# A change to a kernel

A Trainium2 kernel in Tile for eight cores. Each change is traced through the code before it is run; then its result is given, and at the end why.

## The inputs

From the reference program:

~~~python
D_MODEL = 1024
BATCH = 1
SEQ = 2048
DEPTH = 1
CHUNK = 64
D_MIX = D_MODEL
HEAD_DIM = 64
N_HEADS_A = 8
N_HEADS_B = 8
D_A = N_HEADS_A * HEAD_DIM
D_B = N_HEADS_B * HEAD_DIM
SG_BLOCK = 128
Q_BLOCK = 128
D_FF = 2816
CONV_W = 3
EPS = 1e-6
D_IN = 2 * D_A + 3 * D_B + N_HEADS_B
kernel_name = "hymba_gmlp_fox_convffn"
_drawn_inputs = setup_float32
def setup_float32(seed: int = 0) -> dict:
    key = jax.random.key(0)
    ks = jax.random.split(key, 14)
    L = DEPTH
    nrm = jax.random.normal
    return {
        "x": nrm(ks[0], (BATCH, SEQ, D_MODEL), jnp.float32),
        "norm_mix_g": 1.0 + 0.02 * nrm(ks[1], (L, D_MODEL), jnp.float32),
        "w_in": nrm(ks[2], (L, D_MODEL, D_IN), jnp.float32) * D_MODEL ** -0.5,
        "f_bias": 3.0 + 0.5 * nrm(ks[3], (L, N_HEADS_B), jnp.float32),
        "sg_ln_g": 1.0 + 0.02 * nrm(ks[4], (L, N_HEADS_A, HEAD_DIM), jnp.float32),
        "sg_w": nrm(ks[5], (L, N_HEADS_A, SG_BLOCK, SG_BLOCK), jnp.float32) * SG_BLOCK ** -0.5,
        "sg_b": 1.0 + 0.1 * nrm(ks[6], (L, N_HEADS_A, SG_BLOCK), jnp.float32),
        "w_out": nrm(ks[7], (L, D_MIX, D_MODEL), jnp.float32) * D_MIX ** -0.5,
        "norm_ffn_g": 1.0 + 0.02 * nrm(ks[8], (L, D_MODEL), jnp.float32),
        "w_up": nrm(ks[9], (L, D_MODEL, 2 * D_FF), jnp.float32) * D_MODEL ** -0.5,
        "w_conv": nrm(ks[10], (L, CONV_W, 2 * D_FF), jnp.float32) * CONV_W ** -0.5,
        "b_conv": 0.02 * nrm(ks[11], (L, 2 * D_FF), jnp.float32),
        "w_down": nrm(ks[12], (L, D_FF, D_MODEL), jnp.float32) * D_FF ** -0.5,
        "norm_final_g": 1.0 + 0.02 * nrm(ks[13], (D_MODEL,), jnp.float32),
    }
def setup_float32(seed=0):
    import zlib
    import numpy as np
    out = dict(_drawn_inputs(seed))
    spreads = {}
    factors = {'norm_mix_g': 3.347,
     'sg_ln_g': 7.966,
     'norm_ffn_g': 12.255,
     'b_conv': 24.799,
     'norm_final_g': 20.645,
     'sg_b': 2.865}
    for name, (base, spread) in spreads.items():
        noise = np.random.default_rng([zlib.crc32(name.encode()), seed]).standard_normal(out[name].shape)
        drawn = base * np.exp(spread * noise) if base else spread * noise
        out[name] = __import__('jax').numpy.asarray(drawn.astype(out[name].dtype))
    for name, factor in factors.items():
        out[name] = (out[name] * factor).astype(out[name].dtype)
    return out
def setup_inputs():
    return {k: jnp.asarray(v).astype(jnp.bfloat16) for k, v in setup_float32(0).items()}
~~~

## The kernel

This version passes the check below. Parts that the changes do not touch are left out, as marked.

~~~python
import numpy as np
import concourse.bass as bass
from concourse import mybir
from concourse.kernels.custom_comms.operand import get_peer_info
from concourse.libnrt import PhysicalAddress, logical_to_physical_core_id
BF = mybir.dt.bfloat16
F32 = mybir.dt.float32
AF = mybir.ActivationFunctionType
ALU = mybir.AluOpType
AX = mybir.AxisListType
NEG = -1.0e30
EPS = 1e-6
GROUPS = [list(range(8))]
NJ = 22
HC = 24
def input_shard_spec():
    return {"x": (None, ("core_a", "core_b", "hbm"), None)}
def kernel(tc, ins, outs):
    ET = mybir.EngineType
    with tc.manual_schedule(engines={ET.PE, ET.Activation, ET.DVE, ET.SP}):
        _kernel(tc, ins, outs)
def _kernel(tc, ins, outs):
    nc = tc.nc
    out = outs[0]
    V, S, P, T = nc.vector, nc.scalar, nc.gpsimd, nc.tensor
    SYNC = mybir.DependencyInfo(mybir.DependencyClass.Sync, mybir.DependencyReason.DATA)
    def gate(dma, on):
        tc.add_manual_dep(dma.ins, on.ins.name, SYNC, reason="pace the weight loads")
    cpool_cm = tc.sbuf_pool(name="const", bufs=1)
    cpool = cpool_cm.__enter__()
    big_cm = tc.sbuf_pool(name="big", bufs=1)
    big = big_cm.__enter__()
    WO, LATE, X2 = 45056, 45056 + 16384, 45056 + 16384 + 24576
    xs = cpool.tile([128, 2, 1024], BF, name="xs")
    ident = cpool.tile([128, 128], BF, name="ident")
    mask_ts = cpool.tile([128, 128], BF, name="mask_ts")
    mask_st = cpool.tile([128, 128], BF, name="mask_st")
    w_out = big.tile([128, 8, 1024], BF, name="w_out", offset=WO)
    o_last = big.tile([128, 4, 7, 256], BF, name="o_last", offset=WO)
    w_up = [cpool.tile([128, 8, 2, 256], BF, name=f"w_up{c}") for c in range(8)]
    w_up += [big.tile([128, 8, 2, 256], BF, name=f"w_up{c}", offset=LATE + 8192 * (c - 8)) for c in range(8, 11)]
    x2 = big.tile([128, 2, 1024], F32, name="x2", offset=X2)
    prm_a = cpool.tile([128, 24], F32, name="prm_a")
    prm_b = cpool.tile([128, 88], F32, name="prm_b")
    prm_c = cpool.tile([128, 88], F32, name="prm_c")
    gfin = cpool.tile([128, 1024], BF, name="gfin")
    eps = cpool.tile([128, 1], F32, name="eps")
    mhalf = cpool.tile([128, 1], F32, name="mhalf")
    hm = [[cpool.tile([128, 4, 130], BF, name=f"hm{m}{h}") for h in range(2)] for m in range(2)]
    halo_s = cpool.tile([128, 16], BF, name="halo_s")
    halo_r = cpool.tile([128, 9, 16], BF, name="halo_r")
    w_vf = big.tile([128, 8, 520], BF, name="w_vf", offset=0)
    w_qk = [big.tile([128, 8, 512], BF, name=f"w_qk{w}", offset=8320 + 8192 * w) for w in range(2)]
    w_ua = [big.tile([128, 8, 512], BF, name=f"w_ua{w}", offset=8320 + 16384 + 8192 * w) for w in range(2)]
    PT = [big.tile([128, n * 512], BF, name=f"PT{n}", offset=o)
          for n, o in ((1, 31744), (2, 29696), (3, 26624), (4, 35840), (5, 21504), (6, 15360), (7, 8192), (8, 0))]
    w_dn = [big.tile([128, 2, 1024], BF, name=f"w_dn{c}", offset=4096 * c) for c in range(11)]
    r8 = lambda ap: ap.rearrange("(k p) -> k p", p=128)
    prm_in_a = cpool.tile([24, 128], BF, name="prm_in_a")
    fb = cpool.tile([128, 8], BF, name="fb")
    nc.scalar.dma_start(out=prm_in_a[0:8, :], in_=r8(ins["norm_mix_g"][0]))
    nc.scalar.dma_start(out=fb[:], in_=ins["f_bias"][0].partition_broadcast(128))
    for m in range(2):
        nc.sync.dma_start(out=xs[:, m, :], in_=ins["x"][0, m * 128:(m + 1) * 128, :])
    w_in = ins["w_in"][0].rearrange("(k p) c -> p k c", p=128)
    for h in range(2):
        nc.sync.dma_start(out=w_vf[:, 4 * h:4 * h + 4, :], in_=w_in[:, 4 * h:4 * h + 4, 2048:2568])
    for w in range(2):
        nc.sync.dma_start(out=w_qk[w][:], in_=w_in[:, :, 1024 + 512 * w:1536 + 512 * w])
    for w in (1, 0):
        nc.sync.dma_start(out=w_ua[w][:], in_=w_in[:, :, 512 * w:512 * w + 512])
    pp_cm = tc.psum_pool(name="ps", bufs=1)
    pp = pp_cm.__enter__()
    turn = {"n": 0, "A": 0, "B": 0, "mod": 3}
    def bank(b, name, dt=F32, n=1):
        turn["n"] += 1
        return pp.tile([128, (512 if dt == F32 else 1024) * n], dt, name=f"{name}_{turn['n']}", offset=2048 * b)
    with tc.sbuf_pool(name="st1", bufs=1) as sp:
        def ps_1(name, dt=F32):
            turn["A"] += 1
            return bank((turn["A"] - 1) % turn["mod"], name, dt)
        def ps_2(name, dt=F32):
            turn["B"] += 1
            return bank(3 + 2 * ((turn["B"] - 1) % 2), name, dt, 2)
        def ps_t(name, dt=F32):
            return bank(7, name, dt)
        prm_in_b = sp.tile([88, 128], BF, name="prm_in_b")
        prm_in_c = sp.tile([88, 128], BF, name="prm_in_c")
        sel = sp.tile([128, 2], F32, name="sel")
        ones = sp.tile([128, 128], F32, name="ones")
        negtri = sp.tile([128, 128], F32, name="negtri")
        negone = sp.tile([128, 128], F32, name="negone")
        lng = big.tile([128, 512], BF, name="lng", offset=LATE + 20544)
        sgw = big.tile([128, 8, 128], BF, name="sgw", offset=LATE + 21568)
        S.preload_act_table_set("natural_log_exp_and_others")
        warm = sp.tile([128, 512], BF, name="warm")
        V.memset(ones[:], 1.0)
        V.memset(warm[:], 0.0)
        V.memset(negone[:], -1.0)
        V.memset(eps[:], EPS)
        sel_np = np.zeros((128, 2), np.float32)
        for r0, nr in ((0, 24), (64, 3)):
            sel_np[r0:r0 + nr, 0] = -1.0 * (np.arange(nr) % 3 >= 1)
            sel_np[r0:r0 + nr, 1] = -1.0 * (np.arange(nr) % 3 == 2)
        P.dma_start(out=sel[:], in_=nc.inline_tensor(sel_np, name="sel_tab")[:, :])
        P.affine_select(out=ident[:], in_=ones[:], pattern=[[-1, 128]], compare_op=ALU.is_equal, fill=0.0, base=0,
                        channel_multiplier=1)
        P.affine_select(out=negtri[:], in_=negone[:], pattern=[[1, 128]], compare_op=ALU.is_ge, fill=0.0, base=0,
                        channel_multiplier=-1)
        wps0 = ps_t("warm_ps")
        def warm_up(n):
            for _ in range(n):
                T.matmul(wps0[:, 0:512], lhsT=warm[:, 0:128], rhs=warm[:], start=True, stop=True)
        warm_up(9)
        nc.sync.dma_start(out=lng[:], in_=ins["sg_ln_g"][0].rearrange("h d -> (h d)").partition_broadcast(128))
        nc.sync.dma_start(out=prm_in_b[0:44, :], in_=r8(ins["w_conv"][0, 0]))
        nc.sync.dma_start(out=prm_in_b[44:88, :], in_=r8(ins["w_conv"][0, 1]))
        nc.sync.dma_start(out=prm_in_c[0:44, :], in_=r8(ins["w_conv"][0, 2]))
        nc.sync.dma_start(out=prm_in_c[44:88, :], in_=r8(ins["b_conv"][0]))
        qT = big.tile([128, 2048], BF, name="qT", offset=LATE)
        kT = big.tile([128, 2048], BF, name="kT", offset=LATE + 4096)
        vr = big.tile([128, 16, 65], BF, name="vr", offset=LATE + 8192)
        q_snd = big.tile([64, 8, 256], BF, name="q_snd", offset=LATE + 10272)
        k_snd = big.tile([64, 8, 256], BF, name="k_snd", offset=LATE + 14368)
        c_snd = sp.tile([24, 256], BF, name="c_snd")
        v_snd = big.tile([128, 8, 2, 65], BF, name="v_snd", offset=LATE + 18464)
        pair = lambda x: float(np.array([x * 0x10001], np.uint32).view(np.float32)[0])
        one2, mone2 = pair(0x3F80), pair(0xBF80)
        P.memset(kT[64:128, :].bitcast(F32), 0.0)
# ... lines 130 to 133 left out
        zeros = sp.tile([128, 128], BF, name="zeros")
# ... lines 135 to 137 left out
        P.affine_select(out=mask_ts[:], in_=zeros[:], pattern=[[-1, 128]], compare_op=ALU.is_ge, fill=NEG, base=0,
                        channel_multiplier=1)
        P.affine_select(out=mask_st[:], in_=zeros[:], pattern=[[1, 128]], compare_op=ALU.is_ge, fill=NEG, base=0,
                        channel_multiplier=-1)
        P.dma_start(out=sgw[:], in_=ins["sg_w"][0].rearrange("h t s -> t h s"))
        P.dma_start(out=prm_in_a[8:16, :], in_=r8(ins["norm_ffn_g"][0]))
        P.dma_start(out=prm_in_a[16:24, :], in_=ins["sg_b"][0])
        junk = sp.tile([128, 1024], BF, name="junk")
        ss = sp.tile([128, 2], F32, name="ss")
        rs = sp.tile([128, 2], F32, name="rs")
        xn = sp.tile([128, 2, 1024], BF, name="xn")
        hT = sp.tile([128, 8, 256], BF, name="hT")
        tpa = ps_1("tpa", BF)
        T.transpose(tpa[:, 0:8], prm_in_a[0:8, :], ident[0:8, 0:8])
        ssb = sp.tile([128, 2], F32, name="ssb")
        def squares(m):
            S.activation(out=junk[:, 0:512], in_=xs[:, m, 0:512], func=AF.Square, accum_out=ss[:, m:m + 1])
            V.tensor_tensor_reduce(out=xn[:, m, 512:1024], in0=xs[:, m, 512:1024], in1=xs[:, m, 512:1024], scale=1.0 / 1024,
                                   scalar=EPS, op0=ALU.mult, op1=ALU.add, accum_out=ssb[:, m:m + 1])
        def rstd(m):
            S.activation(out=rs[:, m:m + 1], in_=ss[:, m:m + 1], func=AF.Ln, bias=ssb[:, m:m + 1], scale=1.0 / 1024)
            S.activation(out=rs[:, m:m + 1], in_=rs[:, m:m + 1], func=AF.Exp, scale=-0.5)
        tps = []
        def turned(m):
            tps.append(ps_2("tpx", BF))
            for k in range(8):
                T.transpose(tps[m][:, k * 128:(k + 1) * 128], xn[:, m, k * 128:(k + 1) * 128], ident[:])
        def to_hT(m, h):
            V.tensor_tensor(
                out=hT[:, 4 * h:4 * h + 4, m * 128:m * 128 + 128],
                in0=tps[m][:, 512 * h:512 * h + 512].rearrange("p (k t) -> p k t", k=4),
                in1=prm_a[:, 4 * h:4 * h + 4].unsqueeze(2).to_broadcast([128, 4, 128]),
                op=ALU.mult,
            )
        squares(0)
        rstd(0)
        squares(1)
        V.tensor_scalar(out=xn[:, 0, :], in0=xs[:, 0, :], scalar1=rs[:, 0:1], scalar2=None, op0=ALU.mult)
        V.tensor_copy(out=prm_a[:, 0:8], in_=tpa[:, 0:8])
        turned(0)
        rstd(1)
        S.activation(out=xn[:, 1, :], in_=xs[:, 1, :], func=AF.Copy, scale=rs[:, 1:2])
        warm_up(3)
        to_hT(0, 0)
        to_hT(0, 1)
        ls = sp.tile([128, 2, 8], F32, name="ls")
        fa = sp.tile([128, 2, 8], F32, name="fa")
        fe = sp.tile([128, 2, 8], F32, name="fe")
        fps = ps_1("fps")
        vps = ps_2("vps")
        for m in range(2):
            for k in range(8):
                T.matmul(vps[:, m * 512:(m + 1) * 512], lhsT=hT[:, k, m * 128:(m + 1) * 128], rhs=w_vf[:, k, 0:512],
                         start=(k == 0), stop=(k == 7))
                if m == 0 and k == 3:
                    turned(1)
                    to_hT(1, 0)
                    for x in range(4, 8):
                        S.activation(out=hT[:, x, 128:256], in_=tps[1][:, x * 128:(x + 1) * 128], func=AF.Copy,
                                     scale=prm_a[:, x:x + 1])
            for k in range(8):
                T.matmul(fps[:, m * 8:m * 8 + 8], lhsT=hT[:, k, m * 128:(m + 1) * 128], rhs=w_vf[:, k, 512:520],
                         start=(k == 0), stop=(k == 7))
        V.tensor_tensor(out=fa[:], in0=fps[:, 0:16].rearrange("p (m h) -> p m h", m=2),
                        in1=fb[:].unsqueeze(1).to_broadcast([128, 2, 8]), op=ALU.add)
        S.activation(out=fe[:], in_=fa[:], func=AF.Abs)
        S.activation(out=fe[:], in_=fe[:], func=AF.Exp, scale=-1.0)
        S.activation(out=fe[:], in_=fe[:], func=AF.Ln, bias=1.0)
        V.scalar_tensor_tensor(out=ls[:], in0=fa[:], scalar=0.0, in1=fe[:], op0=ALU.min, op1=ALU.subtract)
        ls3 = sp.tile([128, 2, 8, 3], F32, name="ls3")
# ... lines 208 to 215 left out
        ch = sp.tile([24, 256], BF, name="ch")
        cm = sp.tile([24, 256], BF, name="cm")
        r1 = sp.tile([24, 256], F32, name="r1")
        def decay():
            cps = ps_1("cps")
            l0 = ls3[:, 0].rearrange("p h a -> p (h a)")
            l1 = ls3[:, 1].rearrange("p h a -> p (h a)")
            T.matmul(cps[0:24, 0:128], lhsT=l0, rhs=negtri[:], start=True, stop=True)
            T.matmul(cps[0:24, 128:256], lhsT=l0, rhs=negone[:], start=True, stop=False)
            T.matmul(cps[0:24, 128:256], lhsT=l1, rhs=negtri[:], start=False, stop=True)
            V.tensor_copy(out=ch[:], in_=cps[0:24, 0:256])
            V.scalar_tensor_tensor(out=r1[:], in0=ch[:], scalar=sel[0:24, 0:1], in1=cps[0:24, 0:256], op0=ALU.mult, op1=ALU.add)
            V.tensor_copy(out=cm[:], in_=r1[:])
            V.scalar_tensor_tensor(out=c_snd[:], in0=cm[:], scalar=sel[0:24, 1:2], in1=r1[:], op0=ALU.mult, op1=ALU.add)
# ... lines 230 to 247 left out
        with tc.collective(replica_groups=GROUPS, shared_outs=[qT[0:64, :], kT[0:64, :], kT[67:70, :], vr[:]], sems=3) as cc:
# ... lines 249 to 256 left out
            n += cc.remote_dma_broadcast_einops(
                kT[0:64, :].rearrange("p (r t) -> p r t", r=8), k_snd[:], remote_sem=s_qk, rearrange="R p S f -> S p R f")
            cc.wait_inc(s_c, n_c, acquire=[kT[67:70, :]])
            cc.wait_inc(s_qk, n, acquire=[qT[0:64, :], kT[0:64, :]])
            cc.wait_inc(s_v, nv, acquire=[vr[:]])
        nmz = sp.tile([128, 16, 98], BF, name="nmz")
        P.memset(nmz[:].rearrange("p i c -> p (i c)").bitcast(F32), 0.0)
        u = sp.tile([128, 2, 512], BF, name="u")
        va = big.tile([128, 2, 512], F32, name="va", offset=X2)
        cen = big.tile([128, 2, 512], F32, name="cen", offset=X2 + 4096)
        vn = sp.tile([128, 2, 512], BF, name="vn")
        ua_ps = {}
        def ua(half, dst, m, k0=0, k1=8):
            if k0 == 0:
                ua_ps[half, m] = ps_2("uaps")
            ps = ua_ps[half, m]
            for k in range(k0, k1):
                T.matmul(ps[:, 0:512], lhsT=hT[:, k, m * 128:(m + 1) * 128], rhs=w_ua[half][:, k, :],
                         start=(k == 0), stop=(k == 7))
            if k1 == 8:
                S.activation(out=dst[:, m, :], in_=ps[:, 0:512], func=AF.Gelu)
        hv = lambda t: t[:].rearrange("p m (h d) -> p (m h) d", d=64)
        mu = sp.tile([128, 16], F32, name="mu")
        var = sp.tile([128, 16], F32, name="var")
        wT = sp.tile([128, 8, 128], BF, name="wT")
        pre = sp.tile([128, 8], F32, name="pre")
        tot = sp.tile([128, 8], F32, name="tot")
        selr = sp.tile([128, 128], F32, name="selr")
        oh = sp.tile([128, 8], BF, name="oh")
        om = sp.tile([128, 8], BF, name="om")
        o1 = sp.tile([128, 8], F32, name="o1")
        ol2 = sp.tile([128, 8, 2], BF, name="ol2")
# ... lines 289 to 306 left out
        part = big.tile([128, 16, 32], F32, name="part", offset=33792)
        def head_sums(dst):
            src, w = hv(va), 32
            while w > 1:
                P.tensor_tensor(out=part[:, :, 0:w], in0=src[:, :, 0:w], in1=src[:, :, w:2 * w], op=ALU.add)
                src, w = part, w // 2
            P.tensor_tensor(out=dst[:], in0=part[:, :, 0], in1=part[:, :, 1], op=ALU.add)
# ... lines 314 to 316 left out
        def sg_cen():
            head_sums(mu)
            P.tensor_scalar(out=mu[:], in0=mu[:], scalar1=1.0 / 64, scalar2=None, op0=ALU.mult)
            P.tensor_tensor(out=hv(cen), in0=hv(va), in1=mu[:].unsqueeze(2).to_broadcast([128, 16, 64]), op=ALU.subtract)
        def sg_sq():
            P.tensor_tensor(out=va[:], in0=cen[:], in1=cen[:], op=ALU.mult)
        def sg_gain(x):
            m, c = x // 2, slice(256 * (x % 2), 256 * (x % 2) + 256)
            P.tensor_tensor(out=cen[:, m, c], in0=cen[:, m, c], in1=lng[:, c], op=ALU.mult)
        def sg_var():
            head_sums(var)
        def sg_vn():
            S.activation(out=var[:], in_=var[:], func=AF.Ln, bias=eps[:], scale=1.0 / 64)
            S.activation(out=var[:], in_=var[:], func=AF.Exp, scale=-0.5)
            P.tensor_tensor(out=hv(vn), in0=hv(cen), in1=var[:].unsqueeze(2).to_broadcast([128, 16, 64]), op=ALU.mult)
        def sg_wT():
            tpw = ps_1("tpw", BF)
            for h in range(8):
                T.transpose(tpw[:, h * 128:(h + 1) * 128], sgw[:, h, :], ident[:])
            V.tensor_copy(out=wT[:].rearrange("p h t -> p (h t)"), in_=tpw[:])
            P.memset(wT[64:128, :, 0:64], 0.0)
        def conv_prm():
            tpb = ps_1("tpb", BF)
            T.transpose(tpb[:, 0:88], prm_in_b[:], ident[0:88, 0:88])
            T.transpose(tpb[:, 128:216], prm_in_c[:], ident[0:88, 0:88])
            T.transpose(tpb[:, 256:280], prm_in_a[:], ident[0:24, 0:24])
            V.tensor_copy(out=prm_a[:, 8:24], in_=tpb[:, 264:280])
            V.tensor_copy(out=prm_b[:], in_=tpb[:, 0:88])
            V.tensor_copy(out=prm_c[:], in_=tpb[:, 128:216])
        o_snd = sp.tile([128, 16, 64], BF, name="o_snd")
        reduces = []
        pm_of, ov_of, rec_of, p2_of = {}, {}, {}, {}
        def p1_chunk(g, i, b0, b1):
            if g not in pm_of:
                pm_of[g] = sp.tile([128, 2, 4], F32, name="pm", tag="pm", bufs=3)
            ps = ps_1("p1")
            n = (b1 - b0) * 128
            diag = b1 == i + 1
            T.matmul(ps[:, 0:n], lhsT=qT[:, i * 128:(i + 1) * 128], rhs=kT[:, b0 * 128:b1 * 128], start=True, stop=not diag)
            if diag:
                T.matmul(ps[:, n - 128:n], lhsT=ident[:], rhs=mask_ts[:], start=False, stop=True)
            r = V.tensor_reduce(out=pm_of[g][:, i % 2, b0 // 4:b0 // 4 + 1], in_=ps[:, 0:n], axis=AX.X, op=ALU.max)
            reduces.append((n, r))
        def p1_max(g):
            V.tensor_reduce(out=nmz[:, 2 * g:2 * g + 2, 96], in_=pm_of[g][:, :, 0:g // 2 + 1], axis=AX.X, op=ALU.max)
        def rowmax(g):
            tr = ps_1("tr")
            for il in range(2):
                T.matmul(tr[0:97, il * 128:il * 128 + 128], lhsT=nmz[:, 2 * g + il, 0:97], rhs=ident[:], start=True, stop=True)
            V.tensor_copy(out=qT[96:97, g * 256:(g + 1) * 256], in_=tr[96:97, 0:256])
# ... lines 367 to 386 left out
        def pv_part(g, il, b0, b1):
            pt = PT[g]
            if g not in ov_of:
                ov_of[g] = bank(7 if in_t(g) else 2, "ov")
                if g == 3:
                    turn["mod"] = 2
            ov = ov_of[g]
            i = 2 * g + il
            for b in range(b0, b1):
                o0 = b * 256 + (il * 128 if b < 2 * g + 1 else 0)
                T.matmul(ov[:, il * 65:il * 65 + 65], lhsT=pt[:, o0:o0 + 128], rhs=vr[:, b, :], start=(b == 0), stop=(b == i))
        def pv_rec(g):
            rec_of[g] = sp.tile([128, 2], F32, name="rec", tag="rec", bufs=2)
            V.reciprocal(out=rec_of[g][:], in_=ov_of[g][:, 0:130].rearrange("p (i d) -> p i d", i=2)[:, :, 64])
        def pv_norm(g):
            V.tensor_tensor(out=o_snd[:, 2 * g:2 * g + 2, :],
                            in0=ov_of[g][:, 0:130].rearrange("p (i d) -> p i d", i=2)[:, :, 0:64],
                            in1=rec_of[g][:].unsqueeze(2).to_broadcast([128, 2, 64]), op=ALU.mult)
        def attention(extra):
# ... lines 406 to 414 left out
            INF = 1e12
# ... lines 416 to 418 left out
            while p1 or p2 or pv:
# ... lines 420 to 480 left out
                        def mix(t, x):
                            nonlocal pe, dve
                            extra["mix", x]()
                            mixed.append(x)
                            pe = max(pe, t) + (270 if x < 2 else 540)
                            dve = max(dve, pe + hop) + (1100 if x < 2 else 700)
                            if x < 2:
                                later.append((dve + (hop if x else -500), lambda t: mix(t, x + 1)))
# ... lines 489 to 510 left out
                else:
# ... lines 512 to 517 left out
                    if not left(pv, g):
                        def rec(t, g=g):
                            nonlocal dve
                            pv_rec(g)
                            dve = max(dve, t) + 77
                            later.append((dve + hop, lambda t, g=g: norm(t, g)))
                        def norm(t, g):
                            nonlocal dve
                            pv_norm(g)
                            dve = max(dve, t) + 205
                            normed[g] = dve + hop
                        later.append((pe + hop, rec))
            while later:
                it = min(later, key=lambda x: x[0])
                later.remove(it)
                it[1](it[0])
            for f in fill:
                f()
        outa = sp.tile([128, 2, 512], BF, name="outa")
        mix_s = sp.tile([128, 2, 4, 128], BF, name="mix_s")
        mix_o = [sp.tile([128, 4, 128], BF, name=f"mix_o{m}") for m in range(2)]
        wps = {}
        def proj(m, nn, k0, k1):
            c = slice(nn * 512, nn * 512 + 512)
            for k in range(k0, k1):
                T.matmul(wps[m, nn][:], lhsT=mix_s[:, m, k, :] if k < 4 else mix_o[m][:, k - 4, :], rhs=w_out[:, k, c],
                         start=False, stop=(k == 7))
        def pre(m, nn, k):
            if k < 0:
                if (m, nn) == (1, 0):
                    load_early()
                wps[m, nn] = bank((3, 0)[m] + nn, "wps")
                T.matmul(wps[m, nn][:], lhsT=ident[:], rhs=xs[:, m, nn * 512:nn * 512 + 512], start=True, stop=False)
            else:
                proj(m, nn, k, k + 1)
        def sg_mix(hh):
            mx = ps_1("mx")
            for h in range(4):
                T.matmul(mx[:, h * 128:(h + 1) * 128], lhsT=wT[:, 4 * hh + h, :],
                         rhs=vn[:, :, 64 * (4 * hh + h):64 * (4 * hh + h) + 64], start=True, stop=True)
            for h4 in range(4):
                h = 4 * hh + h4
                V.scalar_tensor_tensor(
                    out=outa[:, :, 64 * h:64 * h + 64], in0=mx[:, h4 * 128:(h4 + 1) * 128].rearrange("p (m d) -> p m d", m=2),
                    scalar=prm_a[:, 16 + h:17 + h], in1=u[:, :, 64 * h:64 * h + 64], op0=ALU.add, op1=ALU.mult)
        def sg_out():
            tp = ps_1("tpo", BF)
            for m in range(2):
                for k in range(4):
                    T.transpose(tp[:, m * 512 + k * 128:m * 512 + (k + 1) * 128], outa[:, m, k * 128:(k + 1) * 128], ident[:])
            for m in range(2):
                V.tensor_copy(out=mix_s[:, m].rearrange("p k t -> p (k t)"), in_=tp[:, m * 512:m * 512 + 512])
        def ex(f, pe_cost, act_cost, dve_cost=0):
            f()
            return pe_cost, act_cost, dve_cost
        def u_part(x):
            ua(0, u, x // 4, 2 * (x % 4), 2 * (x % 4) + 2)
            if x == 7:
                S.preload_act_table_set("natural_log_exp_and_others")
        extra = {(7, 7 - x): lambda x=x: ex(lambda: u_part(x), 530, (0, 0, 0, 478, 0, 0, 0, 478 + 1283)[x]) for x in range(8)}
        sg_cen()
        extra[6, 4] = lambda: ex(sg_sq, 0, 0)
        for x, at in enumerate(((6, 3), (6, 2), (6, 1), (6, 0))):
            extra[at] = lambda x=x: ex(lambda: sg_gain(x), 0, 0)
        extra[5, 4] = lambda: ex(sg_wT, 530, 0, 1130)
        extra[4, 2] = lambda: ex(conv_prm, 270, 0, 360)
        extra[5, 5] = lambda: ex(sg_var, 0, 0)
        extra[4, 3] = lambda: ex(sg_vn, 0, 450)
        extra["mix", 0] = lambda: sg_mix(0)
        extra["mix", 1] = lambda: sg_mix(1)
        extra["mix", 2] = lambda: sg_out()
        up_g = ins["w_up"][0].rearrange("(k p) (a c) -> p k a c", p=128, a=2)
        dn = ins["w_down"][0].rearrange("(j p) c -> p j c", p=128)
# ... lines 591 to 598 left out
        def load_early():
            total = sum(cst for cst, _ in reduces)
            acc, marks = 0, []
            for cst, r in reduces:
                marks.append((acc / total, r))
                acc += cst
            for li, (dst, src) in enumerate(early):
                d = nc.sync.dma_start(out=dst, in_=src)
                gate(d, [r for f, r in marks if f <= 0.85 * li / len(early)][-1])
        extra["fill"] = [lambda nn=nn, k=k: pre(1, nn, k) for nn in range(2) for k in range(-1, 4)]
        attention(extra)
        S.preload_act_table_set("silu_and_others")
        o_rcv = sp.tile([128, 2, 8, 64], BF, name="o_rcv")
        with tc.collective(replica_groups=GROUPS, shared_outs=[o_rcv[:]], sems=1) as cc:
            (s_o,) = cc.sems
            n = cc.remote_dma_broadcast_einops(
                o_rcv[:], o_snd[:].rearrange("p (s m) d -> p s m d", s=8), remote_sem=s_o, rearrange="R p S m d -> S p m R d")
            cc.wait_inc(s_o, n, acquire=[o_rcv[:]])
        ss2 = [[sp.tile([128, 1], F32, name=f"ss2{m}{h}") for h in range(2)] for m in range(2)]
        rs2 = [sp.tile([128, 1], F32, name=f"rs2{m}") for m in range(2)]
        gffn = sp.tile([128, 512], BF, name="gffn")
        P.dma_start(out=gffn[:], in_=ins["norm_ffn_g"][0, 0:512].partition_broadcast(128))
        xm = [[big.tile([128, 512], BF, name=f"xm{m}{h}", offset=40960 + 1024 * (2 * m + h)) for h in range(2)] for m in range(2)]
        tph = {}
        def square(m, nn):
            S.activation(out=junk[:, 0:512], in_=wps[m, nn][:], func=AF.Square, scale=1.0 / 32, accum_out=ss2[m][nn][:])
            if nn == 0:
                P.tensor_scalar(out=ss2[m][0][:], in0=ss2[m][0][:], scalar1=EPS, scalar2=None, op0=ALU.add)
            else:
                P.tensor_tensor(out=ss2[m][0][:], in0=ss2[m][0][:], in1=ss2[m][1][:], op=ALU.add)
                P.tensor_tensor(out=rs2[m][:], in0=ss2[m][0][:], in1=mhalf[:, 0:1], op=ALU.pow)
        def normed(m):
            V.scalar_tensor_tensor(out=xm[m][0][:], in0=wps[m, 0][:], scalar=rs2[m][:, 0:1], in1=gffn[:], op0=ALU.mult, op1=ALU.mult)
            S.activation(out=xm[m][1][:], in_=wps[m, 1][:], func=AF.Copy, scale=rs2[m][:, 0:1])
        def flip(m, halves=(0, 1)):
            for h in halves:
                if m == 0:
                    tph[0, h] = bank(5, "tph0", BF) if h == 0 else tph[0, 0][:, 512:1024]
                else:
                    tph[1, h] = bank((2, 7)[h], "tph1", BF)
                for k in range(4):
                    T.transpose(tph[m, h][:, k * 128:(k + 1) * 128], xm[m][h][:, k * 128:(k + 1) * 128], ident[:])
        def gained(m):
            S.copy(out=hm[m][0][:, :, 2:130], in_=tph[m, 0][:, 0:512].rearrange("p (k t) -> p k t", k=4))
            V.tensor_tensor(out=hm[m][1][:, :, 2:130], in0=tph[m, 1][:, 0:512].rearrange("p (k t) -> p k t", k=4),
                            in1=prm_a[:, 12:16].unsqueeze(2).to_broadcast([128, 4, 128]), op=ALU.mult)
        rest = [lambda nn=nn, k=k: pre(0, nn, k) for nn in range(2) for k in range(-1, 4)]
        rest.pop(0)()
        tpo = [bank((6, 5)[m], "tpo2", BF) for m in range(2)]
        for m in (1, 0):
            for k in range(4):
                T.transpose(tpo[m][:, k * 128:(k + 1) * 128], o_rcv[:, m, 2 * k:2 * k + 2, :].rearrange("p r d -> p (r d)"), ident[:])
        arrive = V.tensor_copy(out=mix_o[1][:].rearrange("p k t -> p (k t)"), in_=tpo[1][:, 0:512])
        S.copy(out=mix_o[0][:].rearrange("p k t -> p (k t)"), in_=tpo[0][:, 0:512])
        rest.pop(0)()
        rest.pop(0)()
        for nn in range(2):
            proj(1, nn, 4, 8)
        square(1, 0)
        square(1, 1)
        for f in rest[0:2]:
            f()
        proj(0, 0, 4, 8)
        square(0, 0)
        normed(1)
        for f in rest[2:]:
# ... lines 665 to 667 left out
        gained(1)
        square(0, 1)
        for nn in range(2):
            V.tensor_copy(out=x2[:, 1, nn * 512:nn * 512 + 512], in_=wps[1, nn][:])
        normed(0)
        for nn in range(2):
            S.copy(out=x2[:, 0, nn * 512:nn * 512 + 512], in_=wps[0, nn][:])
        for h in range(2):
            P.tensor_copy(out=halo_s[:, 8 * h:8 * h + 8].rearrange("p (k t) -> p k t", k=4), in_=hm[1][h][:, :, 128:130])
        with tc.collective(replica_groups=GROUPS, shared_outs=[halo_r[:]], sems=1) as cc:
            (s_h,) = cc.sems
            n = cc.remote_dma_broadcast_einops(halo_r[:, 1:9, :], halo_s[:], remote_sem=s_h, repeat="R p f -> S p R f")
            cc.wait_inc(s_h, n, acquire=[halo_r[:]])
        dns = [(w_dn[c][:], dn[:, 2 * c:2 * c + 2, :]) for c in range(11)]
        nc.sync.dma_start(out=gfin[:], in_=ins["norm_final_g"][:].partition_broadcast(128))
        late = dns[0:4]
        for c in range(n_early, 11):
            late += ups[c] + ([dns[c - 1]] if c - 1 >= 4 else [])
        late.append(dns[10])
        for li, (dst, src) in enumerate(late):
            d = nc.sync.dma_start(out=dst, in_=src)
            if li == 0:
                gate(d, arrive)
    pid = nc.vector.partition_id()
    pid_sp = nc.sync.partition_id()
    def to_first(cc, pieces):
        for arm in tc.SwitchCoreId([mybir.EngineType.Pool]):
            rank = arm.logical % 8
            core = lambda r: PhysicalAddress.from_phys(
                logical_to_physical_core_id(arm.logical - rank + r, arm.node_id_4), node_id=arm.node_id_4)
            if rank:
                info = get_peer_info(arm.pa, core(0))
                for sem, dst, src in pieces:
                    cc.remote_dma(dst[:, rank - 1, :], src, remote_sem=sem, pid=info.peer_pid,
                                  routing_id=info.peer_routing_id, dma_engine_mask=info.peer_dma_mask)
            else:
                total = sum(bin(get_peer_info(core(r), core(0)).peer_dma_mask).count("1") for r in range(1, 8))
                cc.wait_entry_barrier(synchronizes=[dst for _, dst, _ in pieces])
                for sem, dst, _ in pieces:
                    cc.wait_inc(sem, total, acquire=[dst])
    with tc.sbuf_pool(name="ffn", bufs=1, reuse_waits="tile") as fp:
        accs = {}
        acts = {}
        def up_mm(ps, m, j, a, c0, c1):
            for k in range(8):
                T.matmul(ps[:, c0:c1], lhsT=w_up[j // 2][:, k, a, (j % 2) * 128:(j % 2) * 128 + 128],
                         rhs=hm[m][k // 4][:, k % 4, c0:c1], start=(k == 0), stop=(k == 7))
        def up_one(m, j, a, c0, pss):
            if m and j % 4 > 1:
                pss.append(pss[0][:, 256:512] if a else bank((6, 5)[j % 4 - 2], "up"))
            else:
                pss.append(bank((2, 7, 0, 1)[2 * (j % 2) + a], "up"))
            up_mm(pss[a], m, j, a, c0, 130)
        def up_all(m, j, c0):
            pss = []
            for a in range(2):
                up_one(m, j, a, c0, pss)
            return pss
        def up(m, j, pss, prev):
            ys, zs = [], []
            for a in range(2):
                c = a * NJ + j
                y = fp.tile([128, 128], F32, name=f"y{a}", tag=f"y{a}", bufs=3)
                S.activation(out=y[:], in_=pss[a][:, 2:130], func=AF.Identity, bias=prm_c[:, 44 + c:45 + c], scale=prm_c[:, c:c + 1])
                ys.append(y)
            if prev is not None:
                gate_up(*prev)
            for a in range(2):
                c = a * NJ + j
                V.scalar_tensor_tensor(out=ys[a][:], in0=pss[a][:, 1:129], scalar=prm_b[:, 44 + c:45 + c], in1=ys[a][:],
                                       op0=ALU.mult, op1=ALU.add)
            for a in range(2):
                c = a * NJ + j
                z = fp.tile([128, 128], BF if a else F32, name=f"z{a}", tag=f"z{a}", bufs=3)
                V.scalar_tensor_tensor(out=z[:], in0=pss[a][:, 0:128], scalar=prm_b[:, c:c + 1], in1=ys[a][:], op0=ALU.mult, op1=ALU.add)
                zs.append(z)
            return zs
        def gate_up(m, j, zs):
            sg = fp.tile([128, 128], BF, name="sg", tag="sg", bufs=3)
            S.activation(out=sg[:], in_=zs[0][:], func=AF.Silu)
            at = fp.tile([128, 128], BF, name="at", tag="at", bufs=9)
            P.tensor_tensor(out=at[:], in0=sg[:], in1=zs[1][:], op=ALU.mult)
            acts[m, j] = at
        def down(m, j, halves=(0, 1)):
            for nn in halves:
                if j == 0:
                    accs[m, nn] = bank((5, 3)[m] + nn, "acc")
                T.matmul(accs[m, nn][:], lhsT=acts[m, j][:], rhs=w_dn[j // 2][:, j % 2, nn * 512:(nn + 1) * 512],
                         start=(j == 0), stop=(j == NJ - 1))
        def finish(m):
            x3 = fp.tile([128, 1024], F32, name="x3", tag="x3", bufs=1)
            xg = fp.tile([128, 1024], F32, name="xg", tag="xg", bufs=1)
            jk = fp.tile([128, 1024], BF, name="jk", tag="jk", bufs=1)
            sf = fp.tile([128, 4], F32, name="sf", tag="sf", bufs=2)
            sm = fp.tile([128, 1], F32, name="sm", tag="sm", bufs=2)
            y = fp.tile([128, 1024], BF, name="yo", tag="yo", bufs=2)
            last = m == 0
            n = 2 if last else 4
            w = 1024 // n
            q = lambda i, w=256: slice(i * w, i * w + w)
            def add(i):
                V.tensor_tensor(out=x3[:, q(i, w)], in0=accs[m, i * w // 512][:, i * w % 512:i * w % 512 + w], in1=x2[:, m, q(i, w)], op=ALU.add)
            def square(i):
                S.activation(out=jk[:, q(i, w)], in_=x3[:, q(i, w)], func=AF.Square, scale=1.0 / 32, accum_out=sf[:, i:i + 1])
            def gain(i):
                P.tensor_tensor(out=xg[:, q(i)], in0=x3[:, q(i)], in1=gfin[:, q(i)], op=ALU.mult)
            def bias(i):
                P.tensor_scalar(out=sf[:, i:i + 1], in0=sf[:, i:i + 1], scalar1=EPS, scalar2=None, op0=ALU.add)
            def scale():
                for i in range(1, n):
                    P.tensor_tensor(out=sf[:, 0:1], in0=sf[:, 0:1], in1=sf[:, i:i + 1], op=ALU.add)
                P.tensor_tensor(out=sm[:], in0=sf[:, 0:1], in1=mhalf[:, 0:1], op=ALU.pow)
            def mul(i):
                if not last:
                    P.tensor_scalar(out=y[:, q(i)], in0=xg[:, q(i)], scalar1=sm[:, 0:1], scalar2=None, op0=ALU.mult)
                elif i < 2:
                    S.activation(out=y[:, q(i)], in_=xg[:, q(i)], func=AF.Copy, scale=sm[:, 0:1])
                else:
                    V.scalar_tensor_tensor(out=y[:, q(i)], in0=x3[:, q(i)], scalar=sm[:, 0:1], in1=gfin[:, q(i)],
                                           op0=ALU.mult, op1=ALU.mult)
            def send():
                o3 = out[0].rearrange("(r m p) c -> m p r c", m=2, p=128)[m]
                if last:
                    order = (0, 2, 1, 3)
                    to_first(fcc, [(fcc.sems[i], o_last[:, i], y[:, q(i)]) for i in order])
                    with tc.If(pid_sp == 0):
                        nc.sync.dma_start(out=o3[:, 0, :], in_=y[:])
                        for i in order:
                            nc.sync.dma_start(out=o3[:, 1:8, q(i)], in_=o_last[:, i])
                else:
                    to_first(fcc, [(fcc.sems[4], o_first[:], y[:])])
                    with tc.If(pid_sp == 0):
                        nc.sync.dma_start(out=o3[:, 0, :], in_=y[:])
                        nc.sync.dma_start(out=o3[:, 1:8, :], in_=o_first[:])
            f = lambda g, *i: lambda: [g(x) for x in i]
            if last:
                return [f(add, 0), f(square, 0), f(gain, 0, 1), f(bias, 0), f(add, 1), f(square, 1), scale, f(mul, 0, 2, 1, 3), send]
            pcs = [f(add, 0)] + [lambda i=i: (add(i), square(i - 1), gain(i - 1)) for i in range(1, 4)]
            return pcs + [lambda: (square(3), gain(3), bias(0)), scale] + [f(mul, i) for i in range(4)] + [send]
        def halo():
            for h in range(2):
                V.tensor_copy(out=hm[0][h][:, :, 0:2],
                              in_=halo_r[:, :, 8 * h:8 * h + 8].rearrange("p r f -> p r f")[:, bass.ds(pid, 1), :].rearrange("p r (k t) -> p (r k) t", k=4))
        def edge():
            e = bank(3, "edge")
            for h in range(2):
                for k in range(4):
                    T.matmul(e[:, 8 * h + 2 * k:8 * h + 2 * k + 2], lhsT=xm[0][h][:, k * 128:(k + 1) * 128], rhs=ident[:, 126:128],
                             start=True, stop=True)
            S.copy(out=hm[1][0][:, :, 0:2], in_=e[:, 0:8].rearrange("p (k t) -> p k t", k=4))
            V.tensor_tensor(out=hm[1][1][:, :, 0:2], in0=e[:, 8:16].rearrange("p (k t) -> p k t", k=4),
                            in1=prm_a[:, 12:16].unsqueeze(2).to_broadcast([128, 4, 2]), op=ALU.mult)
        o_first = fp.tile([128, 7, 1024], BF, name="o_first")
        fcc_cm = tc.collective(replica_groups=GROUPS, shared_outs=[o_last[:], o_first[:]], sems=5)
        fcc = fcc_cm.__enter__()
        steps = [(m, j) for m in (1, 0) for j in range(NJ)]
        pend, done = [], False
        nd, prev = 0, None
        for x, (m, j) in enumerate(steps):
            if x == NJ - 6:
                halo()
            if x == 0:
                pss = [up_all(1, jj, HC) for jj in range(3)] + [[]]
                up_one(1, 3, 0, HC, pss[3])
                edge()
                up_one(1, 3, 1, HC, pss[3])
                for jj in range(4):
                    for a in range(2):
                        up_mm(pss[jj][a], 1, jj, a, 0, HC)
            zs = up(m, j, pss[x] if x < 4 else up_all(m, j, 0), prev)
            while nd <= x - max(4, 3 + x // 11):
                down(*steps[nd])
                nd += 1
            prev = (m, j, zs)
            if x == 9:
                flip(0)
                gained(0)
            if nd >= NJ and not done:
                done = True
                pend = finish(1)
            if pend:
                pend.pop(0)()
        gate_up(*prev)
        left = [j for _, j in steps[nd:]]
        for j in left[:-1]:
            down(0, j, (0,))
        for j in left[:2]:
            down(0, j, (1,))
        down(0, NJ - 1, (0,))
        for j in left[2:]:
            down(0, j, (1,))
        for f in finish(0):
            f()
        fcc_cm.__exit__(None, None, None)
    pp_cm.__exit__(None, None, None)
    big_cm.__exit__(None, None, None)
    cpool_cm.__exit__(None, None, None)
~~~

## The check

Each version is built for the chip and then run in the instruction-level simulator with its race detector on. The run must end, and the outputs must be finite and agree with the reference within bounds. A version can fail by a data race, a semaphore race, a deadlock, NaN or inf, wrong values, a read of memory that it has not written, or a refusal by the build. The simulator fills memory that was never written with NaN and refuses most reads of bytes that still belong to an earlier tile. Tile gives a tile its slot at its first write; tiles of one tag take their slots in the order in which the code first writes them, while other ready work may be reordered; a deadlock over slots is found when the kernel is built.

## Change 1, to the kernel above

~~~diff
--- before.py
+++ after.py
@@ -36,7 +36,7 @@
     mask_ts = cpool.tile([128, 128], BF, name="mask_ts")
     mask_st = cpool.tile([128, 128], BF, name="mask_st")
     w_out = big.tile([128, 8, 1024], BF, name="w_out", offset=WO)
-    o_last = big.tile([128, 4, 7, 256], BF, name="o_last", offset=WO)
+    o_last = big.tile([128, 7, 1024], BF, name="o_last", offset=WO)
     w_up = [cpool.tile([128, 8, 2, 256], BF, name=f"w_up{c}") for c in range(8)]
     w_up += [big.tile([128, 8, 2, 256], BF, name=f"w_up{c}", offset=LATE + 8192 * (c - 8)) for c in range(8, 11)]
     x2 = big.tile([128, 2, 1024], F32, name="x2", offset=X2)
@@ -690,7 +690,7 @@
                 gate(d, arrive)
     pid = nc.vector.partition_id()
     pid_sp = nc.sync.partition_id()
-    def to_first(cc, pieces):
+    def to_first(cc, pieces, sent=()):
         for arm in tc.SwitchCoreId([mybir.EngineType.Pool]):
             rank = arm.logical % 8
             core = lambda r: PhysicalAddress.from_phys(
@@ -700,10 +700,11 @@
                 for sem, dst, src in pieces:
                     cc.remote_dma(dst[:, rank - 1, :], src, remote_sem=sem, pid=info.peer_pid,
                                   routing_id=info.peer_routing_id, dma_engine_mask=info.peer_dma_mask)
-            else:
+            elif sent is not None:
+                got = list(sent) + pieces
                 total = sum(bin(get_peer_info(core(r), core(0)).peer_dma_mask).count("1") for r in range(1, 8))
-                cc.wait_entry_barrier(synchronizes=[dst for _, dst, _ in pieces])
-                for sem, dst, _ in pieces:
+                cc.wait_entry_barrier(synchronizes=[dst for _, dst, _ in got])
+                for sem, dst, _ in got:
                     cc.wait_inc(sem, total, acquire=[dst])
     with tc.sbuf_pool(name="ffn", bufs=1, reuse_waits="tile") as fp:
         accs = {}
@@ -745,65 +746,74 @@
         def gate_up(m, j, zs):
             sg = fp.tile([128, 128], BF, name="sg", tag="sg", bufs=3)
             S.activation(out=sg[:], in_=zs[0][:], func=AF.Silu)
-            at = fp.tile([128, 128], BF, name="at", tag="at", bufs=9)
+            at = fp.tile([128, 128], BF, name="at", tag="at", bufs=18)
             P.tensor_tensor(out=at[:], in0=sg[:], in1=zs[1][:], op=ALU.mult)
             acts[m, j] = at
-        def down(m, j, halves=(0, 1)):
-            for nn in halves:
-                if j == 0:
-                    accs[m, nn] = bank((5, 3)[m] + nn, "acc")
-                T.matmul(accs[m, nn][:], lhsT=acts[m, j][:], rhs=w_dn[j // 2][:, j % 2, nn * 512:(nn + 1) * 512],
-                         start=(j == 0), stop=(j == NJ - 1))
+        def down(m, j, part):
+            c0, n, b = ((0, 512, 5 - 2 * m), (512, 512, 6 - 2 * m), (512, 256, 6), (768, 256, 3))[part]
+            if j == 0:
+                accs[m, part] = bank(b, "acc")
+            T.matmul(accs[m, part][:, 0:n], lhsT=acts[m, j][:], rhs=w_dn[j // 2][:, j % 2, c0:c0 + n],
+                     start=(j == 0), stop=(j == NJ - 1))
         def finish(m):
             x3 = fp.tile([128, 1024], F32, name="x3", tag="x3", bufs=1)
-            xg = fp.tile([128, 1024], F32, name="xg", tag="xg", bufs=1)
             jk = fp.tile([128, 1024], BF, name="jk", tag="jk", bufs=1)
             sf = fp.tile([128, 4], F32, name="sf", tag="sf", bufs=2)
             sm = fp.tile([128, 1], F32, name="sm", tag="sm", bufs=2)
             y = fp.tile([128, 1024], BF, name="yo", tag="yo", bufs=2)
-            last = m == 0
-            n = 2 if last else 4
-            w = 1024 // n
-            q = lambda i, w=256: slice(i * w, i * w + w)
-            def add(i):
-                V.tensor_tensor(out=x3[:, q(i, w)], in0=accs[m, i * w // 512][:, i * w % 512:i * w % 512 + w], in1=x2[:, m, q(i, w)], op=ALU.add)
-            def square(i):
-                S.activation(out=jk[:, q(i, w)], in_=x3[:, q(i, w)], func=AF.Square, scale=1.0 / 32, accum_out=sf[:, i:i + 1])
-            def gain(i):
-                P.tensor_tensor(out=xg[:, q(i)], in0=x3[:, q(i)], in1=gfin[:, q(i)], op=ALU.mult)
-            def bias(i):
-                P.tensor_scalar(out=sf[:, i:i + 1], in0=sf[:, i:i + 1], scalar1=EPS, scalar2=None, op0=ALU.add)
-            def scale():
+            o3 = out[0].rearrange("(r m p) c -> m p r c", m=2, p=128)[m]
+            def add(c):
+                i = c.start // 256
+                acc, c0 = (accs[m, i // 2], 512 * (i // 2)) if m or not i else (accs[0, i], 256 * i)
+                V.tensor_tensor(out=x3[:, c], in0=acc[:, c.start - c0:c.stop - c0], in1=x2[:, m, c], op=ALU.add)
+            def square(i, c):
+                S.activation(out=jk[:, c], in_=x3[:, c], func=AF.Square, scale=1.0 / 32, accum_out=sf[:, i:i + 1])
+            def bias():
+                P.tensor_scalar(out=sf[:, 0:1], in0=sf[:, 0:1], scalar1=EPS, scalar2=None, op0=ALU.add)
+            def scale(n):
                 for i in range(1, n):
                     P.tensor_tensor(out=sf[:, 0:1], in0=sf[:, 0:1], in1=sf[:, i:i + 1], op=ALU.add)
                 P.tensor_tensor(out=sm[:], in0=sf[:, 0:1], in1=mhalf[:, 0:1], op=ALU.pow)
+            q = lambda i: slice(256 * i, 256 * i + 256)
+            if m == 0:
+                yb = fp.tile([128, 1024], BF, name="yb")
+                lo, hi = slice(0, 512), slice(512, 1024)
+                add(lo)
+                square(0, lo)
+                P.tensor_tensor(out=yb[:, lo], in0=x3[:, lo], in1=gfin[:, lo], op=ALU.mult)
+                first = [(fcc.sems[0], o_last[:, :, lo], yb[:, lo])]
+                to_first(fcc, first, None)
+                bias()
+                add(q(2))
+                square(1, q(2))
+                add(q(3))
+                square(2, q(3))
+                V.tensor_tensor(out=yb[:, hi], in0=x3[:, hi], in1=gfin[:, hi], op=ALU.mult)
+                scale(3)
+                to_first(fcc, [(fcc.sems[1], o_last[:, :, hi], yb[:, hi]), (fcc.sems[2], rs_last[:], sm[:])], first)
+                V.tensor_scalar(out=y[:], in0=yb[:], scalar1=sm[:, 0:1], scalar2=None, op0=ALU.mult)
+                for r in range(7):
+                    if r in (2, 5):
+                        S.activation(out=o_last[:, r, :], in_=o_last[:, r, :], func=AF.Copy, scale=rs_last[:, r, :])
+                    else:
+                        V.tensor_scalar(out=o_last[:, r, :], in0=o_last[:, r, :], scalar1=rs_last[:, r, :], scalar2=None, op0=ALU.mult)
+                with tc.If(pid_sp == 0):
+                    nc.sync.dma_start(out=o3[:, 0, :], in_=y[:])
+                    for r in range(7):
+                        nc.sync.dma_start(out=o3[:, 1 + r, :], in_=o_last[:, r, :])
+                return
+            def gain(i):
+                P.tensor_tensor(out=x3[:, q(i)], in0=x3[:, q(i)], in1=gfin[:, q(i)], op=ALU.mult)
             def mul(i):
-                if not last:
-                    P.tensor_scalar(out=y[:, q(i)], in0=xg[:, q(i)], scalar1=sm[:, 0:1], scalar2=None, op0=ALU.mult)
-                elif i < 2:
-                    S.activation(out=y[:, q(i)], in_=xg[:, q(i)], func=AF.Copy, scale=sm[:, 0:1])
-                else:
-                    V.scalar_tensor_tensor(out=y[:, q(i)], in0=x3[:, q(i)], scalar=sm[:, 0:1], in1=gfin[:, q(i)],
-                                           op0=ALU.mult, op1=ALU.mult)
+                P.tensor_scalar(out=y[:, q(i)], in0=x3[:, q(i)], scalar1=sm[:, 0:1], scalar2=None, op0=ALU.mult)
             def send():
-                o3 = out[0].rearrange("(r m p) c -> m p r c", m=2, p=128)[m]
-                if last:
-                    order = (0, 2, 1, 3)
-                    to_first(fcc, [(fcc.sems[i], o_last[:, i], y[:, q(i)]) for i in order])
-                    with tc.If(pid_sp == 0):
-                        nc.sync.dma_start(out=o3[:, 0, :], in_=y[:])
-                        for i in order:
-                            nc.sync.dma_start(out=o3[:, 1:8, q(i)], in_=o_last[:, i])
-                else:
-                    to_first(fcc, [(fcc.sems[4], o_first[:], y[:])])
-                    with tc.If(pid_sp == 0):
-                        nc.sync.dma_start(out=o3[:, 0, :], in_=y[:])
-                        nc.sync.dma_start(out=o3[:, 1:8, :], in_=o_first[:])
-            f = lambda g, *i: lambda: [g(x) for x in i]
-            if last:
-                return [f(add, 0), f(square, 0), f(gain, 0, 1), f(bias, 0), f(add, 1), f(square, 1), scale, f(mul, 0, 2, 1, 3), send]
-            pcs = [f(add, 0)] + [lambda i=i: (add(i), square(i - 1), gain(i - 1)) for i in range(1, 4)]
-            return pcs + [lambda: (square(3), gain(3), bias(0)), scale] + [f(mul, i) for i in range(4)] + [send]
+                to_first(fcc, [(fcc.sems[3], o_first[:], y[:])])
+                with tc.If(pid_sp == 0):
+                    nc.sync.dma_start(out=o3[:, 0, :], in_=y[:])
+                    nc.sync.dma_start(out=o3[:, 1:8, :], in_=o_first[:])
+            pcs = [lambda: add(q(0))] + [lambda i=i: (add(q(i)), square(i - 1, q(i - 1)), gain(i - 1)) for i in range(1, 4)]
+            pcs += [lambda: (square(3, q(3)), gain(3), bias()), lambda: scale(4)]
+            return pcs + [lambda i=i: mul(i) for i in range(4)] + [send]
         def halo():
             for h in range(2):
                 V.tensor_copy(out=hm[0][h][:, :, 0:2],
@@ -817,12 +827,14 @@
             S.copy(out=hm[1][0][:, :, 0:2], in_=e[:, 0:8].rearrange("p (k t) -> p k t", k=4))
             V.tensor_tensor(out=hm[1][1][:, :, 0:2], in0=e[:, 8:16].rearrange("p (k t) -> p k t", k=4),
                             in1=prm_a[:, 12:16].unsqueeze(2).to_broadcast([128, 4, 2]), op=ALU.mult)
+        rs_last = fp.tile([128, 7, 1], F32, name="rs_last")
+        P.memset(rs_last[:], 1.0)
         o_first = fp.tile([128, 7, 1024], BF, name="o_first")
-        fcc_cm = tc.collective(replica_groups=GROUPS, shared_outs=[o_last[:], o_first[:]], sems=5)
+        fcc_cm = tc.collective(replica_groups=GROUPS, shared_outs=[o_last[:], o_first[:], rs_last[:]], sems=4)
         fcc = fcc_cm.__enter__()
         steps = [(m, j) for m in (1, 0) for j in range(NJ)]
         pend, done = [], False
-        nd, prev = 0, None
+        nd, nq, prev = 0, 0, None
         for x, (m, j) in enumerate(steps):
             if x == NJ - 6:
                 halo()
@@ -836,8 +848,15 @@
                         up_mm(pss[jj][a], 1, jj, a, 0, HC)
             zs = up(m, j, pss[x] if x < 4 else up_all(m, j, 0), prev)
             while nd <= x - max(4, 3 + x // 11):
-                down(*steps[nd])
+                m_, j_ = steps[nd]
+                for part in (0, 1) if m_ else (0, 2):
+                    down(m_, j_, part)
                 nd += 1
+            if x >= NJ + 10:
+                for _ in range(2):
+                    if nq < nd - NJ:
+                        down(0, nq, 3)
+                        nq += 1
             prev = (m, j, zs)
             if x == 9:
                 flip(0)
@@ -848,16 +867,15 @@
             if pend:
                 pend.pop(0)()
         gate_up(*prev)
-        left = [j for _, j in steps[nd:]]
-        for j in left[:-1]:
-            down(0, j, (0,))
-        for j in left[:2]:
-            down(0, j, (1,))
-        down(0, NJ - 1, (0,))
-        for j in left[2:]:
-            down(0, j, (1,))
-        for f in finish(0):
-            f()
+        for part, j in [(0, j) for j in range(nd - NJ, NJ - 1)] + [(3, j) for j in range(nq, nd - NJ)]:
+            down(0, j, part)
+        for j in range(nd - NJ, nd - NJ + 3):
+            down(0, j, 2)
+        down(0, NJ - 1, 0)
+        for part, j0 in ((2, nd - NJ + 3), (3, max(nq, nd - NJ))):
+            for j in range(j0, NJ):
+                down(0, j, part)
+        finish(0)
         fcc_cm.__exit__(None, None, None)
     pp_cm.__exit__(None, None, None)
     big_cm.__exit__(None, None, None)
~~~

### Trace

1. Hunks in order.
- `o_last` becomes `[128, 7, 1024]` BF at WO. It is still 14336 bytes over `w_out`.
- `to_first` gains `sent`. With `None`, the rank 0 arm does nothing; with a list, it waits for those pieces too.
- Tag `at` goes from 9 to 18 buffers.
- `down` takes a part. Parts 0 and 1 are 512 wide; parts 2 and 3 are 256 wide in banks 6 and 3.
- `finish` loses `xg` and gains `yb`. Its m=0 branch sends unscaled rows plus `sm`, then scales `o_last` after arrival.
- `rs_last` is new, with a memset; `sems` goes from 5 to 4.
- The loop gains `nq`, and the tail order of the downs changes.

2. Space.
- `at` adds 2304 bytes, `yb` 2048 and `rs_last` 28 before padding; `xg` frees 4096. Net growth is 284 bytes.
- Printed const tiles: 4096 (`xs`), 768, 65536 (`w_up`), 96+352+352, 2048, 8, 4160, 32+288, about 77736.
- `big` ends at 86016+8192=94208.
- ffn: 3072+1536+768+768+4608+4096+2048+40+4096+2048+28+14336, about 37444.
- The sum is near 209388 against about 208 KiB, so about 3.4 KB remain before padding. The space closes on that sum.

3. Do the banks collide?
- For m=1, parts 0 and 1 give `5 - 2*1`=3 and `6 - 2*1`=4. For m=0, part 0 is bank 5, part 2 is bank 6 and part 3 is bank 3.
- Bank 3 held `accs[1, 0]`. At x=26, `nd <= 26-5` makes nd=22, so `finish(1)` starts there; its four adds pop at x=26 to 29.
- Part 3 first runs at x=NJ+10=32, after all readers of bank 3 are issued, and Tile orders the reuse.
- Banks 5 and 6 are used by `up_one` only under `if m and j % 4 > 1`, so x is at most 21, while part 0 of m=0 begins at x=27.
- Each m=0 group has its own bank, so no `start` clears another group's written bits.

4. Is every j accumulated once?
- x=32: threshold 5, nd=28, six j ready, nq goes to 2. x=33: threshold 6, nd stays 28, nq=4. x=34: nd=29, nq=6. x=35: nd=30, nq=8. x=36: nd=31, nine ready, nq=9.
- After that it gains one per trip. x=43: nd=38, nq=16.
- Tail: part 0 does 16 to 20, then 21. Part 3's first range is `range(16, 16)`, empty. Part 2 does 16, 17, 18, then 19 to 21. Part 3 does 16 to 21.
- Each part covers 0 to 21 in order, so `start` and `stop` fall correctly.

5. Could 18 `at` slots deadlock?
- Step s is written at trip s+1 and reuses the slot of step s-18. Step 40 reuses step 22 (m=0, j=0), whose last reader, part 3, is at x=32, while the write comes at x=41.
- Steps 41, 42 and 43 reuse j=1, 2, 3, read at x=32, 33, 33.
- Every releasing read is issued well before the write that needs it. No cycle forms.

6. `finish(1)`.
- `square(i-1)` reads `x3` before `gain(i-1)` multiplies it in place, and Tile orders that write after the read. `mul` then reads the gained `x3`.
- There are 11 pieces, popped at x=26 to 36, so the one-buffer tags `x3` and `jk` are free for `finish(0)`.

7. `finish(0)` arithmetic.
- `add(lo)`: i=0, `accs[0, 0]`, c0=0. `add(q(2))`: `accs[0, 2]`, 512-512=0. `add(q(3))`: `accs[0, 3]`, 768-768=0.
- `sf` columns 0, 1, 2 are written by squares, column 0 gets EPS, and `scale(3)` sums them.
- `yb` rounds to BF16 once more before scaling. That is an error near 2^-8 relative, not a gross one. On rank 0 each received row is scaled by its own `rs_last`, which is right.

8. Semaphores.
- Indices 0 (lo), 1 (hi), 2 (`rs_last`) and 3 (`o_first`) all lie below `sems=4`, with one send from each of seven peers.
- The first call with `None` makes no wait on rank 0. The second builds `got` from three pieces and waits on each with `cc.wait_inc(sem, total, acquire=[dst])`.
- The waits dropped from the first call reappear before any use on rank 0. `total` counts mask bits, not bytes, so the 4-byte `sm` send changes nothing there.

9. Operand legality. `rs_last[:, r, :]` is a `[128, 1]` F32 scalar in SBUF; the Trainium skill's Vector engine page allows a per-partition scalar operand, and an ACTIVATE takes a pointer scale. All new Pool operands are in SBUF. The new PSUM reads are by V, one PSUM input each.

10. Who writes `o_last` before its first read, on every core?
- Previously the only reads were the DMAs inside `with tc.If(pid_sp == 0):`.
- Now `V.tensor_scalar(out=o_last[:, r, :], in0=o_last[:, r, :], scalar1=rs_last[:, r, :], ...)`, and S.activation for r in (2, 5), stand before that If, so all eight cores execute them.
- Ranks 1 to 7 send `remote_dma(dst[:, rank - 1, :], ...)` to `core(0)` only. Nothing arrives in their own `o_last`, and the `acquire` waits sit in the rank 0 arm.

11. What are those bytes on ranks 1 to 7?
- `P.memset(rs_last[:], 1.0)` supplies the scalar on every core. No matching write exists for `o_last`.
- Both tiles start at WO=45056; the last data written there is `w_out`, read by `proj` through `w_out[:, k, c]`. Bytes 0 to 14335 of `o_last` lie inside its 16384.
- So V at r=0 reads `w_out`'s weights under the name `o_last`. The check states that most reads of bytes still belonging to an earlier tile are refused.
- Could the values cause harm? They are finite and times 1.0, and the If keeps them out of the output. If the simulator judged only by NaN, the read would be harmless. By the stated ownership rule it is not.
- Listing `o_last[:]` in `shared_outs` may register the tile, but it writes no bytes on these cores.

12. Weighing. Sums, banks, slots and semaphores hold. The one fault found is the unguarded read of `o_last` on seven cores, met on every schedule at the end of `finish(0)`. The forecast is a refused read of another tile's data. The remaining doubt is whether entry to the collective hands those bytes over to `o_last` on cores that receive nothing.

Verdict before the run: it reads memory that it has not written, or goes out of bounds (chance of passing: 41 in 100).

### Result

The version read memory that it had not written, or went out of bounds.

~~~text
concourse.bass_interp.WorkerFailure: Worker process crashed during simulation: 2 (exit code 1), 3 (exit code 1), 4 (exit code 1), 5 (exit code 1), 6 (exit code 1), 7 (exit code 1)
Worker 2 raised RuntimeError: Attempt to read data for sbuf tensor o_last_107 (id: 11) accessed memory that's potentially conflicting with
- w_out_106 (line 38, id: 10)
(The other workers' errors are in this exception's `raised`, and on stderr.)
~~~

## Trying a fix

Step 11 found this, from step 10's readers. `o_last_107` (id 11) is read over `w_out_106` (id 10) at WO; the named workers, 2 to 7, are cores that receive nothing. A repair must give `o_last` local bytes before the collective is entered, beside the `rs_last` memset.

~~~diff
--- before.py
+++ after.py
@@ -830,4 +830,5 @@
         rs_last = fp.tile([128, 7, 1], F32, name="rs_last")
         P.memset(rs_last[:], 1.0)
+        P.memset(o_last[:].rearrange("p r c -> p (r c)").bitcast(F32), 0.0)
         o_first = fp.tile([128, 7, 1024], BF, name="o_first")
         fcc_cm = tc.collective(replica_groups=GROUPS, shared_outs=[o_last[:], o_first[:], rs_last[:]], sems=4)
~~~

The memset writes all 14336 bytes on every core, after the last `proj` read of `w_out`, so the scaling reads zeros on cores 1 to 7. No space is added. The new risk is its order against the remote writes on core 0; it stands before the collective's entry, as the `rs_last` memset does, so the entry barrier should cover it. Left over are faults that the crash hid: a race in the split waits, or the extra BF16 rounding. Chance of passing: 80 in 100.

The patched version passed the check.

The pass confirms that local bytes in `o_last` on every core end the refusal, and that the memset before the collective's entry brings no race; the patched version was not run on a chip. It cures the fault. Core 0 now also fills a tile that its peers overwrite, and the entry must follow that write. The try's "must" is too strong: keeping the scaling of `o_last` off the cores that receive nothing, as the output DMAs already are under `tc.If(pid_sp == 0)`, would also remove the read. With the patch those cores still scale a buffer whose values nothing uses, but they now read the zeros that they wrote themselves.

## Why change 1 failed

The rule is the checker's: most reads of bytes that still belong to an earlier tile are refused, these among them, on whichever core they happen. Before the change, `o_last` was read only by the DMAs under `tc.If(pid_sp == 0)`, on the one core that its peers write to. The change placed the scaling of `o_last` ahead of that test, so cores with no write to the tile read it too.

On a chip the code shows no harm: the other cores would multiply stale weights by the 1.0 of `rs_last`, and the output DMAs stay under that test.

The trace in hindsight. Steps 10 and 11 decided it, with the right pair and cause. The result settles the doubt in step 12: entry to the collective does not hand the bytes over on cores that receive nothing. The message names six of the seven such cores.

Step 3 holds: `finish(1)` starts at x=26 and its four adds pop at x=26 to 29. Step 4's counts recount correctly: nq reaches 9 at x=36 and 16 at x=43. Step 6's eleven pieces (4 + 2 + 4 + 1) also hold.

Step 2's list of printed const tiles leaves out `prm_in_a` (256 bytes) and `fb` (16 bytes), without effect on the verdict. The const tiles come to 78008, the sum to 209660, and about 3,200 bytes remain before padding.

Padding is left out of that sum; the failing version and the patched version were both built, which settles that the space sufficed.

To carry over. When a change moves compute on a receive buffer out of a one-core guard, check which cores actually get data into that buffer, and whose bytes the others would read, above all where the buffer overlays an earlier tile.
